# SSD decay factors in the even mixer: cumulative sums computed once, broadcast through DRAM, and combined per head in the exponential

A Trainium2 kernel in Tile, reviewed for correctness before it was run.

## The reference

~~~python
import math
import jax, jax.numpy as jnp
from jax import lax
import numpy as np
D_MODEL = 2048
BATCH = 1
SEQ = 256
DEPTH = 2
SB_HEADS = 8
SB_HEAD_DIM = 128
SB_WIDTH = SB_HEADS * SB_HEAD_DIM
Q_BLOCK = 128
SSM_HEAD_DIM = 64
SSM_INNER = D_MODEL // 2
SSM_HEADS = SSM_INNER // SSM_HEAD_DIM
SSM_GROUPS = 2
SSM_STATE = 128
SSM_CONV = 4
SSM_CHUNK = 128
CONV_DIM = SSM_INNER + 2 * SSM_GROUPS * SSM_STATE
D_IN_EVEN = 3 * SB_WIDTH + SSM_INNER + CONV_DIM + SSM_HEADS
MIX_WIDTH = SB_WIDTH + SSM_INNER
DIL_HEAD_DIM = 128
DIL_WIDTH = D_MODEL
DIL_HEADS = DIL_WIDTH // DIL_HEAD_DIM
DIL_PATTERNS = ((128, 1), (512, 4), (2048, 16))
DIL_BLOCK = 128
D_FF = 5632
FFN_CONV = 3
EPS = 1e-6
N_EVEN = (DEPTH + 1) // 2
N_ODD = DEPTH // 2
kernel_name = 'hybrid_stickbreak_ssd_dilated_convffn'
def rms_norm(x, w):
    xf = x.astype(jnp.float32)
    y = xf * lax.rsqrt(jnp.mean(xf * xf, axis=-1, keepdims=True) + EPS)
    return (y * w.astype(jnp.float32)).astype(x.dtype)
def causal_dwconv(x, w, b):
    K, C = w.shape
    y = lax.conv_general_dilated(x, w[:, None, :].astype(x.dtype), window_strides=(1,),
                                 padding=[(K - 1, 0)], dimension_numbers=('NWC', 'WIO', 'NWC'),
                                 feature_group_count=C)
    return y + b.astype(x.dtype)
def stick_breaking_attention(q, k, v):
    Bsz, T, H, Dh = q.shape
    nb = T // Q_BLOCK
    scale = Dh ** -0.5
    qb = q.reshape(Bsz, nb, Q_BLOCK, H, Dh).transpose(1, 0, 2, 3, 4)
    key_pos = jnp.arange(T)
    def block(args):
        qi, i = args
        z = jnp.einsum('bqhd,bkhd->bhqk', qi, k) * scale
        q_pos = i * Q_BLOCK + jnp.arange(Q_BLOCK)
        mask = key_pos[None, :] < q_pos[:, None]
        log_beta = jax.nn.log_sigmoid(z)
        log_keep = jnp.where(mask, log_beta - z, 0.0)
        later = lax.cumsum(log_keep, axis=3, reverse=True) - log_keep
        w = jnp.where(mask, jnp.exp(log_beta + later), 0.0)
        return jnp.einsum('bhqk,bkhd->bqhd', w, v)
    out = lax.map(block, (qb, jnp.arange(nb)))
    return out.transpose(1, 0, 2, 3, 4).reshape(Bsz, T, H, Dh)
def ssd_scan(x, dt, a, b_in, c_in):
    Bsz, T, H, P = x.shape
    G, N = b_in.shape[2], b_in.shape[3]
    R = H // G
    L = SSM_CHUNK
    C = T // L
    xdt = (x * dt[..., None]).reshape(Bsz, C, L, G, R, P)
    a_cs = jnp.cumsum((dt * a).reshape(Bsz, C, L, G, R), axis=2)
    bc = b_in.reshape(Bsz, C, L, G, N)
    cc = c_in.reshape(Bsz, C, L, G, N)
    seg = a_cs[:, :, :, None] - a_cs[:, :, None]
    causal = jnp.tril(jnp.ones((L, L), bool))[:, :, None, None]
    decay = jnp.exp(jnp.where(causal, seg, -jnp.inf))
    scores = jnp.einsum('bclgn,bcsgn->bclsg', cc, bc)
    y_diag = jnp.einsum('bclsgr,bcsgrp->bclgrp', scores[..., None] * decay, xdt)
    decay_to_end = jnp.exp(a_cs[:, :, -1:] - a_cs)
    states = jnp.einsum('bclgn,bclgr,bclgrp->bcgrpn', bc, decay_to_end, xdt)
    chunk_decay = jnp.exp(a_cs[:, :, -1])
    def step(h, inp):
        s_c, d_c = inp
        return h * d_c[..., None, None] + s_c, h
    h0 = jnp.zeros((Bsz, G, R, P, N), jnp.float32)
    _, prev = lax.scan(step, h0, (jnp.moveaxis(states, 1, 0), jnp.moveaxis(chunk_decay, 1, 0)))
    prev = jnp.moveaxis(prev, 0, 1)
    y_off = jnp.einsum('bclgn,bcgrpn,bclgr->bclgrp', cc, prev, jnp.exp(a_cs))
    return (y_diag + y_off).reshape(Bsz, T, H, P)
def even_mixer(hn, w_in, conv_w, conv_b, dt_bias, a_log, d_skip, ssm_norm_w, w_out):
    Bsz, T, _ = hn.shape
    f32 = jnp.float32
    proj = hn @ w_in
    cuts = [SB_WIDTH, 2 * SB_WIDTH, 3 * SB_WIDTH, 3 * SB_WIDTH + SSM_INNER,
            3 * SB_WIDTH + SSM_INNER + CONV_DIM]
    q, k, v, z, xbc, dt = jnp.split(proj, cuts, axis=-1)
    heads = lambda t: t.astype(f32).reshape(Bsz, T, SB_HEADS, SB_HEAD_DIM)
    o_a = stick_breaking_attention(heads(q), heads(k), heads(v)).reshape(Bsz, T, SB_WIDTH)
    xbc = jax.nn.silu(causal_dwconv(xbc, conv_w, conv_b)).astype(f32)
    xs, b_in, c_in = jnp.split(xbc, [SSM_INNER, SSM_INNER + SSM_GROUPS * SSM_STATE], axis=-1)
    dt = jax.nn.softplus(dt.astype(f32) + dt_bias.astype(f32))
    a = -jnp.exp(a_log.astype(f32))
    xs = xs.reshape(Bsz, T, SSM_HEADS, SSM_HEAD_DIM)
    y = ssd_scan(xs, dt, a, b_in.reshape(Bsz, T, SSM_GROUPS, SSM_STATE),
                 c_in.reshape(Bsz, T, SSM_GROUPS, SSM_STATE))
    y = y + d_skip.astype(f32)[:, None] * xs
    y = y.reshape(Bsz, T, SSM_INNER) * jax.nn.silu(z.astype(f32))
    o_b = rms_norm(y, ssm_norm_w)
    o = jnp.concatenate([o_a, o_b], axis=-1).astype(hn.dtype)
    return o @ w_out
def dilated_branch(q, k, v, window, dilation):
    Bsz, T, H, Dh = q.shape
    span = dilation * DIL_BLOCK
    T_pad = -(-T // span) * span
    M = T_pad // dilation
    nb = M // DIL_BLOCK
    reach = window // dilation
    def to_sub(t):
        t = jnp.pad(t, ((0, 0), (0, T_pad - T), (0, 0), (0, 0)))
        t = t.reshape(Bsz, M, dilation, H, Dh).transpose(0, 2, 1, 3, 4)
        return t.reshape(Bsz, dilation, nb, DIL_BLOCK, H, Dh)
    def with_prev(t):
        prev = jnp.pad(t, ((0, 0), (0, 0), (1, 0), (0, 0), (0, 0), (0, 0)))[:, :, :-1]
        return jnp.concatenate([prev, t], axis=3)
    def from_sub(t):
        rest = t.shape[4:]
        t = jnp.moveaxis(t.reshape((Bsz, dilation, M) + rest), 1, 2)
        return t.reshape((Bsz, T_pad) + rest)[:, :T]
    qs = to_sub(q)
    kb, vb = with_prev(to_sub(k)), with_prev(to_sub(v))
    s = jnp.einsum('brnqhe,brnkhe->brnhqk', qs, kb) * (Dh ** -0.5)
    qi = jnp.arange(DIL_BLOCK)[:, None]
    kj = jnp.arange(2 * DIL_BLOCK)[None, :]
    dist = qi + DIL_BLOCK - kj
    band = (dist >= 0) & (dist <= reach)
    mask = band[None] & ((jnp.arange(nb)[:, None, None] > 0) | (kj >= DIL_BLOCK)[None])
    s = jnp.where(mask[None, None, :, None], s, -jnp.inf)
    m = jnp.max(s, axis=-1, keepdims=True)
    p = jnp.exp(s - m)
    den = jnp.sum(p, axis=-1)
    o = jnp.einsum('brnhqk,brnkhe->brnqhe', p, vb) / jnp.swapaxes(den, -1, -2)[..., None]
    lse = jnp.swapaxes(m[..., 0] + jnp.log(den), -1, -2)
    return from_sub(o), from_sub(lse)
def dilated_mixture_attention(q, k, v):
    outs, lses = zip(*[dilated_branch(q, k, v, w, d) for (w, d) in DIL_PATTERNS])
    wts = jax.nn.softmax(jnp.stack(lses, 0), axis=0)
    return jnp.einsum('gbth,gbthe->bthe', wts, jnp.stack(outs, 0))
def odd_mixer(hn, w_in, w_out):
    Bsz, T, _ = hn.shape
    proj = (hn @ w_in).astype(jnp.float32)
    q, k, v = [t.reshape(Bsz, T, DIL_HEADS, DIL_HEAD_DIM) for t in jnp.split(proj, 3, axis=-1)]
    o = dilated_mixture_attention(q, k, v).reshape(Bsz, T, DIL_WIDTH).astype(hn.dtype)
    return o @ w_out
def conv_ffn(hn, w_gate, w_up, conv_w, conv_b, w_down):
    g = causal_dwconv(hn @ w_gate, conv_w, conv_b)
    return (jax.nn.silu(g) * (hn @ w_up)) @ w_down
def setup_inputs(seed: int = 0) -> dict:
    key = jax.random.key(seed)
    ks = iter(jax.random.split(key, 32))
    nrm = lambda shape, scale: jax.random.normal(next(ks), shape, jnp.float32) * scale
    gain = lambda shape: 1.0 + 0.02 * jax.random.normal(next(ks), shape, jnp.float32)
    dt0 = jnp.exp(jax.random.uniform(next(ks), (N_EVEN, SSM_HEADS), jnp.float32,
                                     math.log(1e-3), math.log(1e-1)))
    return {
        'x': nrm((BATCH, SEQ, D_MODEL), 1.0),
        'mix_norm_w': gain((DEPTH, D_MODEL)),
        'ffn_norm_w': gain((DEPTH, D_MODEL)),
        'final_norm_w': gain((D_MODEL,)),
        'ev_w_in': nrm((N_EVEN, D_MODEL, D_IN_EVEN), D_MODEL ** -0.5),
        'ev_conv_w': nrm((N_EVEN, SSM_CONV, CONV_DIM), SSM_CONV ** -0.5),
        'ev_conv_b': nrm((N_EVEN, CONV_DIM), 0.01),
        'ev_dt_bias': dt0 + jnp.log(-jnp.expm1(-dt0)),
        'ev_a_log': jnp.log(jax.random.uniform(next(ks), (N_EVEN, SSM_HEADS), jnp.float32, 1.0, 16.0)),
        'ev_d_skip': 1.0 + 0.1 * jax.random.normal(next(ks), (N_EVEN, SSM_HEADS), jnp.float32),
        'ev_ssm_norm_w': gain((N_EVEN, SSM_INNER)),
        'ev_w_out': nrm((N_EVEN, MIX_WIDTH, D_MODEL), MIX_WIDTH ** -0.5),
        'od_w_in': nrm((N_ODD, D_MODEL, 3 * DIL_WIDTH), D_MODEL ** -0.5),
        'od_w_out': nrm((N_ODD, DIL_WIDTH, D_MODEL), DIL_WIDTH ** -0.5),
        'ffn_w_gate': nrm((DEPTH, D_MODEL, D_FF), D_MODEL ** -0.5),
        'ffn_w_up': nrm((DEPTH, D_MODEL, D_FF), D_MODEL ** -0.5),
        'ffn_conv_w': nrm((DEPTH, FFN_CONV, D_FF), FFN_CONV ** -0.5),
        'ffn_conv_b': nrm((DEPTH, D_FF), 0.01),
        'ffn_w_down': nrm((DEPTH, D_FF, D_MODEL), D_FF ** -0.5),
    }
def reference(x, mix_norm_w, ffn_norm_w, final_norm_w, ev_w_in, ev_conv_w, ev_conv_b,
              ev_dt_bias, ev_a_log, ev_d_skip, ev_ssm_norm_w, ev_w_out, od_w_in, od_w_out,
              ffn_w_gate, ffn_w_up, ffn_conv_w, ffn_conv_b, ffn_w_down):
    h = x
    for layer in range(DEPTH):
        hn = rms_norm(h, mix_norm_w[layer])
        i = layer // 2
        if layer % 2 == 0:
            mix = even_mixer(hn, ev_w_in[i], ev_conv_w[i], ev_conv_b[i], ev_dt_bias[i],
                             ev_a_log[i], ev_d_skip[i], ev_ssm_norm_w[i], ev_w_out[i])
        else:
            mix = odd_mixer(hn, od_w_in[i], od_w_out[i])
        h = h + mix.astype(h.dtype)
        f = conv_ffn(rms_norm(h, ffn_norm_w[layer]), ffn_w_gate[layer], ffn_w_up[layer],
                     ffn_conv_w[layer], ffn_conv_b[layer], ffn_w_down[layer])
        h = h + f.astype(h.dtype)
    return rms_norm(h, final_norm_w)
_drawn_inputs = setup_inputs
def setup_inputs(seed=0):
    import zlib
    import numpy as np
    out = dict(_drawn_inputs(seed))
    spreads = {}
    factors = {'ffn_norm_w': 3.292,
     'final_norm_w': 2.863,
     'ev_conv_b': 6.533,
     'ev_ssm_norm_w': 4.587,
     'ffn_conv_b': 8.0}
    for name, (base, spread) in spreads.items():
        noise = np.random.default_rng([zlib.crc32(name.encode()), seed]).standard_normal(out[name].shape)
        drawn = base * np.exp(spread * noise) if base else spread * noise
        out[name] = __import__('jax').numpy.asarray(drawn.astype(out[name].dtype))
    for name, factor in factors.items():
        out[name] = (out[name] * factor).astype(out[name].dtype)
    return out
~~~

## The kernel before

This version passed the check below.

~~~python
from contextlib import ExitStack
import numpy as np
import concourse.bass as bass
import concourse.tile as tile
from concourse import mybir
from concourse._compat import with_exitstack
F32 = mybir.dt.float32
F32R = mybir.dt.float32r
I32 = mybir.dt.int32
AF = mybir.ActivationFunctionType
ALU = mybir.AluOpType
P = 128
T = 256
NT = T // P
D = 2048
KT = D // P
FF = 5632
FT = FF // P
CH = 4
SBH = 8
SBW = 1024
SSH = 16
SSP = 64
INNER = 1024
CONV = 1536
DILH = 16
EPS = 1e-6
ISD = 128.0 ** -0.5
NEG = -3.0e38
WN = 512
WG = D // WN
OUT_SHAPE = (NT, WG, P, WN)
_PAR = {}
_NPAR = 0
def _par(name, n):
    global _NPAR
    _PAR[name] = _NPAR
    _NPAR += n
_par("mixw", 2 * KT)
_par("ffnw", 2 * KT)
_par("ecw", 4 * 12)
_par("ecb", 12)
_par("ssmw", 8)
_par("dskip", 8)
_par("fcw", 2 * 3 * FT)
_par("fcb", 2 * FT)
_par("dtb", SSH)
_par("alog", SSH)
class Trunk:
    def __init__(self, ctx, tc, a):
        self.tc = tc
        self.nc = tc.nc
        self.a = a
        pool = lambda name, bufs, **kw: ctx.enter_context(tc.tile_pool(name=name, bufs=bufs, **kw))
        self.cst = pool("cst", 1)
        self.hp = pool("hp", 1)
        self.xp = pool("xp", KT)
        self.wraw = pool("wraw", 4)
        self.whl = pool("whl", 3)
        self.ev = pool("ev", 3)
        self.nrm = pool("nrm", 2)
        pool("gap", 1).tile([P, 48], F32, name="gap")
        self.acc = pool("acc", 4, space=bass.MemoryType.PSUM)
        self.aux = pool("aux", 4, space=bass.MemoryType.PSUM)
        self.n = 0
        self.bg = []
        self.last = None
    def nm(self, s):
        self.n += 1
        return f"{s}{self.n}"
    def phase(self):
        return self.tc.tile_pool(name=self.nm("ph"), bufs=2)
    def big(self, tag, bufs, dt=F32R):
        return self.ph.tile([P, 512], dt, tag=tag, name=self.nm(tag), bufs=bufs)
    def t256(self, name, bufs=2, w=T, dt=F32):
        return self.ph.tile([P, w], dt, tag=name, name=self.nm(name), bufs=bufs)
    def norm_tile(self, name, w=T):
        return self.nrm.tile([P, w], F32, tag=name, name=self.nm(name))
    def psum(self):
        return self.aux.tile([P, 512], F32, tag="aux", name=self.nm("aux"))
    def par(self, name, i, n=1):
        o = _PAR[name] + i
        return self.params[:, o : o + n]
    def prep(self, src, pieces=1, between=None, apart=False, off=48):
        nc = self.nc
        ch, ncol = src.shape[-2:]
        n = ch * ncol
        raw = self.wraw.tile([P, CH * 272], F32, tag="raw", name=self.nm("raw"))[:, :n]
        hl = self.whl.tile([P, CH * 544], F32R, tag="hl", name=self.nm("hl"))
        raw = raw.rearrange("p (c n) -> p c n", n=ncol)
        if apart:
            both = hl = tuple(
                hl[:, o : o + n].rearrange("p (c n) -> p c n", n=ncol) for o in (48, 48 + n + 16)
            )
        else:
            off = min(off, CH * 544 - 2 * n)
            hl = hl[:, off : off + 2 * n].rearrange("p (c t n) -> p c t n", t=2, n=ncol)
            both = (hl[:, :, 0], hl[:, :, 1])
        n = ch // pieces
        parts = [slice(i * n, (i + 1) * n) for i in range(pieces)]
        for i, s in enumerate(parts):
            nc.sync.dma_start(raw[:, s], src[:, s])
            if between is not None:
                between(i)
        for s in parts:
            hi, lo = both[0][:, s], both[1][:, s]
            nc.scalar.copy(hi, raw[:, s])
            nc.vector.tensor_tensor(lo, raw[:, s], hi.bitcast(F32), ALU.subtract)
        return hl
    def log_exp(self):
        with self.tc.issue_after(self.last.ins):
            self.last = self.nc.scalar.preload_act_table_set("natural_log_exp_and_others")
    def exp(self, *args, **kw):
        with self.tc.issue_after(self.last.ins):
            return self.nc.scalar.activation(*args, **kw)
    def banks(self, pool):
        return [pool.tile([P, 512], F32, tag=pool.name, name=self.nm("acc")) for _ in range(2)]
    def chan(self, accs, hl, xs, k0, start, stop):
        for nt in range(2):
            for k in range(CH):
                for w in range(2):
                    n = (2 - w) * T
                    self.nc.tensor.matmul(
                        accs[nt][:, :n], hl[w][:, k, nt * P : (nt + 1) * P], xs[k0 + k][:, :n],
                        start=start and k == w == 0, stop=stop and w == 1 and k == CH - 1,
                    )
    def tok(self, accs, hl, xs, k0, start, stop):
        mm = self.nc.tensor.matmul
        ncol = hl.shape[-1]
        part = lambda x, p, tt: x[:, p * T + tt * P : p * T + (tt + 1) * P]
        for tt in range(NT):
            if ncol == T:
                both = lambda k: mm(
                    accs[tt], part(xs[k0 + k], 0, tt), hl[:, k].rearrange("p t n -> p (t n)"),
                    start=start and k == 0, stop=stop and k == CH - 1,
                )
                for k in range(CH - 1):
                    both(k)
                for k in range(CH):
                    mm(accs[tt][:, :T], part(xs[k0 + k], 1, tt), hl[:, k, 0, :], start=False, stop=False)
                both(CH - 1)
            else:
                for n, (p, w) in enumerate(((0, 0), (1, 0), (0, 1))):
                    for k in range(CH):
                        mm(
                            accs[tt][:, :ncol], part(xs[k0 + k], p, tt), hl[:, k, w, :],
                            start=start and n == k == 0, stop=stop and n == 2 and k == CH - 1,
                        )
    def products(self, jobs, xs, order=None, late=False):
        state = [None] * len(jobs)
        waiting = []
        def chunk(i, ci):
            kind, panel, done = jobs[i]
            od = order or range(panel.shape[0])
            if ci == 0:
                state[i] = self.banks(self.aux if late and i == 2 else self.acc)
            if late and i == ci == 0:
                hl = self.prep(panel[od[ci]], CH, xs.load)
            else:
                hl = self.prep(panel[od[ci]], apart=kind == self.chan)
            kind(state[i], hl, xs, od[ci] * CH, ci == 0, ci == len(od) - 1)
            if waiting and i == 2 and ci:
                waiting.pop(0)()
            if ci == len(od) - 1:
                if late and i < 2:
                    waiting.append(lambda: done(state[i]))
                else:
                    done(state[i])
            self.tick()
        n = [j[1].shape[0] for j in jobs]
        for ci in range(n[0]):
            chunk(0, ci)
            chunk(1, ci)
        for i in range(2, len(jobs)):
            for ci in range(n[i]):
                chunk(i, ci)
    def tick(self):
        for g in list(self.bg):
            if next(g, self) is self:
                self.bg.remove(g)
    def total(self, acc):
        nc = self.nc
        t = self.ev.tile([P, T], F32, tag="ev", name=self.nm("ev"))
        nc.scalar.copy(t, acc[:, T:])
        nc.vector.tensor_tensor(t, acc[:, :T], t, ALU.add)
        return t
    def padded(self, n, count):
        out = [self.t256(f"pad{i}", 1, n + T) for i in range(count)]
        for t in out:
            self.nc.gpsimd.memset(t[:, :n], 0.0)
        return out
    def rsqrt(self, y, x, w):
        nc = self.nc
        v = nc.vector
        t = self.norm_tile("nt", w)
        v.tensor_scalar(t.bitcast(I32), x.bitcast(I32), 1, None, ALU.logical_shift_right)
        v.tensor_scalar(y.bitcast(I32), t.bitcast(I32), -1.0, 1597463007.0, ALU.mult, ALU.add)
        v.tensor_scalar(x, x, -0.5, None, ALU.mult)
        for _ in range(3):
            v.tensor_tensor(t, y, y, ALU.mult)
            v.tensor_tensor(t, t, x, ALU.mult)
            v.scalar_tensor_tensor(y, t, 1.5, y, ALU.add, ALU.mult)
    def stats(self, sums, inv):
        nc = self.nc
        ps = self.psum()
        for tt in range(NT):
            for i, s in enumerate(sums):
                nc.tensor.matmul(
                    ps[:, tt : tt + 1], s[:, tt * P : (tt + 1) * P], inv[:, 0:1],
                    start=i == 0, stop=i == len(sums) - 1,
                )
        ms = self.norm_tile("ms", NT)
        nc.vector.tensor_scalar(ms, ps[:, :NT], EPS, None, ALU.add)
        col = self.norm_tile("rcol", NT)
        self.rsqrt(col, ms, NT)
        yield col
        pb = self.psum()
        for tt in range(NT):
            nc.tensor.matmul(
                pb[:, tt * P : (tt + 1) * P], col[:, tt : tt + 1].broadcast_to([P, P]), self.ident, start=True, stop=True
            )
        bc = self.norm_tile("rbc")
        nc.scalar.copy(bc, pb[:, :T])
        yield bc
    def token_scale(self, sums, wait, gap):
        for _ in range(wait):
            yield
        st = self.stats(sums, self.invd)
        self.rcol = next(st)
        for _ in range(gap):
            yield
        self.rbc = next(st)
    def square(self, sums, src, alone):
        nc = self.nc
        if alone:
            t = self.nrm.tile([P, T], F32, tag=f"sum{len(sums)}", name=self.nm("sum"), bufs=1)
            nc.scalar.activation(t, src, AF.Square)
            sums.append(t)
        else:
            sq = self.nrm.tile([P, T], F32, tag="sq", name=self.nm("sq"), bufs=4)
            nc.scalar.activation(sq, src, AF.Square)
            nc.gpsimd.tensor_tensor(sums[-1], sums[-1], sq, ALU.add)
    def split_scaled(self, src, w):
        nc = self.nc
        x = self.xp.tile([P, 512], F32R, tag="x", name=self.nm("x"))
        nc.scalar.activation(x[:, :T], src, AF.Copy, scale=w)
        nc.vector.scalar_tensor_tensor(x[:, T:], src, w, x[:, :T].bitcast(F32), ALU.mult, ALU.subtract)
        return x
    def split2(self, src, hi, lo):
        nc = self.nc
        nc.scalar.copy(hi, src)
        nc.vector.tensor_tensor(lo, src, hi.bitcast(F32), ALU.subtract)
    def split(self, src, x):
        self.split2(src, x[:, :T], x[:, T:])
    def project(self, panels, xs, normw, order=None):
        nc = self.nc
        sums = []
        out = []
        def done(g):
            def f(accs):
                for nt, acc in enumerate(accs):
                    kt = 2 * g + nt
                    h = self.h[kt]
                    nc.vector.tensor_tensor(h, acc[:, T:], h, ALU.add)
                    nc.vector.tensor_tensor(h, acc[:, :T], h, ALU.add)
                    out.append(self.split_scaled(h, normw(kt)))
                    self.square(sums, h, kt == 0)
            return f
        self.products([(self.chan, panels[g], done(g)) for g in range(KT // 2)], xs, order)
        return out, sums
    def turn(self):
        for _ in range(12):
            yield
        for g in range(WG):
            for tt in range(NT):
                ps = self.psum()
                block = self.hq[g][:, :, tt * P : (tt + 1) * P]
                for i in range(4):
                    self.nc.tensor.transpose(ps[:, i * P : (i + 1) * P], block[:, i], self.ident)
                self.nc.scalar.copy(block, ps.rearrange("p (i c) -> p i c", c=P))
                yield
                yield
                yield
                yield
    def wide(self, acc, hl, xs, k0, tt, start, stop):
        part = lambda x, p: x[:, p * T + tt * P : p * T + (tt + 1) * P]
        ch = hl.shape[1]
        for n, (p, w) in enumerate(((0, 0), (1, 0), (0, 1))):
            for k in range(ch):
                self.nc.tensor.matmul(
                    acc, part(xs[k0 + k], p), hl[:, k, w, :],
                    start=start and n == k == 0, stop=stop and n == 2 and k == ch - 1,
                )
    def finish(self, panels, xs, out):
        nc = self.nc
        v = nc.vector
        ss = self.norm_tile("ss", NT * WG)
        ys = []
        n = panels.shape[1]
        ch = panels.shape[-2]
        def done(g, tt, acc):
            h = self.hq[g][:, :, tt * P : (tt + 1) * P]
            a4 = acc.rearrange("p (i c) -> p i c", c=P)
            v.tensor_tensor(h, a4, h, ALU.add)
            nc.scalar.activation(a4, h, AF.Square, accum_out=ss[:, tt * WG + g : tt * WG + g + 1])
            y = self.xp.tile([P, WN], F32R, tag="x", name=self.nm("x")).bitcast(F32)
            v.tensor_tensor(
                y.rearrange("p (i c) -> p i c", c=P), h,
                self.finw[:, g * WN : (g + 1) * WN].rearrange("p (i c) -> p i c", c=P), ALU.mult,
            )
            ys.append(y)
        def norm(tt):
            s = lambda g: ss[:, tt * WG + g : tt * WG + g + 1]
            last = s(WG - 1)
            part = self.norm_tile("fp", 1)
            v.tensor_scalar(part, s(0), 1.0 / D, EPS, ALU.mult, ALU.add)
            for g in range(1, WG - 1):
                v.scalar_tensor_tensor(part, s(g), 1.0 / D, part, ALU.mult, ALU.add)
            half = self.norm_tile("fh", 1)
            v.tensor_scalar(half, part, -0.5, None, ALU.mult)
            r, t, m = (self.norm_tile(n, 1) for n in ("fr", "ft", "fm"))
            self.exp(r, last, AF.Ln, bias=part, scale=1.0 / D)
            self.exp(r, r, AF.Exp, scale=-0.5)
            v.scalar_tensor_tensor(m, last, -0.5 / D, half, ALU.mult, ALU.add)
            v.scalar_tensor_tensor(t, r, m, r, ALU.mult, ALU.mult)
            v.scalar_tensor_tensor(r, t, 1.5, r, ALU.add, ALU.mult)
            for g in range(WG):
                y = ys[NT * g + tt]
                if g == 2:
                    nc.scalar.activation(y, y, AF.Copy, scale=r)
                    nc.scalar.dma_start(out[tt, g], y)
                else:
                    v.tensor_scalar(y, y, r, None, ALU.mult)
                    nc.sync.dma_start(out[tt, g], y)
        held = []
        for g in range(WG):
            accs = self.banks(self.acc)
            for ci in range(n):
                hl = self.prep(panels[g, ci], off=0)
                if g == 1 and ci == 0:
                    self.log_exp()
                if g == WG - 1 and ci >= n - 3:
                    held.append((hl, ci))
                    continue
                for tt in range(NT):
                    self.wide(accs[tt], hl, xs, ci * ch, tt, ci == 0, ci == n - 1)
                self.tick()
            for tt in range(NT):
                for hl, ci in held:
                    self.wide(accs[tt], hl, xs, ci * ch, tt, False, ci == n - 1)
                done(g, tt, accs[tt])
                if held:
                    norm(tt)
    def ffn(self, l, xs, sums, normw, out=None):
        nc = self.nc
        act = [self.big("act", FT) for _ in range(FT)]
        if out is not None:
            self.finw = self.t256("finw", 1, D)
            nc.sync.dma_start(self.finw, self.a["finw"])
            self.bg.append(self.turn())
        self.bg.append(self.token_scale(sums, 2, 2))
        gpad = self.padded(2, 3)
        sil = {}
        def gate(g):
            def f(accs):
                for nt, acc in enumerate(accs):
                    j = 2 * g + nt
                    gp = gpad[j % 3]
                    nc.vector.tensor_tensor(gp[:, 2:], self.total(acc), self.rbc, ALU.mult)
                    c = self.t256("cv", 4)
                    w = lambda i: self.par("fcw", (l * 3 + i) * FT + j)
                    nc.scalar.activation(c, gp[:, 2:], AF.Copy, scale=w(2))
                    nc.vector.scalar_tensor_tensor(c, gp[:, 1 : T + 1], w(1), c, ALU.mult, ALU.add)
                    nc.vector.scalar_tensor_tensor(c, gp[:, :T], w(0), c, ALU.mult, ALU.add)
                    self.last = nc.scalar.activation(c, c, AF.Silu, bias=self.par("fcb", l * FT + j))
                    nc.gpsimd.tensor_tensor(c, c, self.rbc, ALU.mult)
                    sil[j] = c
            return f
        def up(g):
            def f(accs):
                for nt, acc in enumerate(accs):
                    j = 2 * g + nt
                    u = self.total(acc)
                    nc.vector.tensor_tensor(u, u, sil.pop(j), ALU.mult)
                    self.split(u, act[j])
            return f
        jobs = []
        for g in range(FT // 2):
            jobs.append((self.chan, self.a["wg"][l, g], gate(g)))
            jobs.append((self.chan, self.a["wu"][l, g], up(g)))
        self.products(jobs, xs)
        if out is not None:
            return self.finish(self.a["wd1"], act, out)
        return self.project(self.a["wd0"], act, normw)
    def stick(self, q, k, v, o):
        nc = self.nc
        W = 2 * (T + P)
        yield
        e = self.t256("sbe", 1, W)
        sp = self.t256("sbs", 1, W)
        parts = (slice(0, 2 * T), slice(2 * T, W))
        za, zb = self.psum(), self.psum()
        zs = (za, zb[:, :T])
        for i in range(2):
            nc.tensor.matmul(za[:, i * T : (i + 1) * T], k[i][:, :P], q[i], start=True, stop=True)
            nc.tensor.matmul(zb[:, i * P : (i + 1) * P], k[i][:, P:], q[i][:, P:], start=True, stop=True)
        for z, s in zip(zs, parts):
            nc.scalar.activation(e[:, s], z, AF.Abs)
        self.exp(e, e, AF.Exp, scale=-1.0)
        self.exp(e, e, AF.Ln, bias=1.0)
        for z, s in zip(zs, parts):
            nc.vector.scalar_tensor_tensor(sp[:, s], z, 0.0, e[:, s], ALU.max, ALU.add)
            nc.vector.tensor_tensor(e[:, s], z, sp[:, s], ALU.subtract)
        lb = e
        two = lambda t, s, c: t[:, s].rearrange("p (i c) -> p i c", c=c)
        m = self.lt.unsqueeze(1).broadcast_to([P, 2, P])
        def mask(t):
            for d in (two(t, parts[0], T)[:, :, :P], two(t, parts[1], P)):
                nc.gpsimd.tensor_tensor(d, d, m, ALU.mult)
        mask(sp)
        hi = self.t256("sbh", 1, W, F32R)
        lo = self.t256("sbl", 1, W, F32R)
        nc.scalar.copy(hi, sp)
        nc.vector.tensor_tensor(lo, sp, hi.bitcast(F32), ALU.subtract)
        yield
        yield
        yield
        yield
        la, lp = self.psum(), self.psum()[:, :T]
        late = two(la, parts[0], T)[:, :, P:]
        for n, x in enumerate((hi, lo)):
            nc.tensor.matmul(la, self.gtr, x[:, parts[0]], start=n == 0, stop=False)
            nc.tensor.matmul(lp, self.gtr, x[:, parts[1]], start=n == 0, stop=n == 1)
        for n, x in enumerate((hi, lo)):
            nc.tensor.matmul(late, self.onesr, two(x, parts[1], P), start=False, stop=n == 1)
        for l, s in zip((la, lp), parts):
            nc.vector.tensor_tensor(lb[:, s], lb[:, s], l, ALU.subtract)
        self.exp(lb, lb, AF.Exp)
        mask(lb)
        while not v:
            yield
        yield
        yield
        for i in range(2):
            op = self.psum()
            hs = slice(i * P, (i + 1) * P)
            nc.tensor.matmul(op[:, :T], v[0][:, hs], lb[:, i * T : (i + 1) * T], start=True, stop=False)
            nc.tensor.matmul(op[:, P:T], v[1][:, hs], two(lb, parts[1], P)[:, i], start=False, stop=True)
            self.split(op[:, :T], o[i])
    def dilated(self, q, k, v, o):
        nc = self.nc
        W = T + P
        yield
        t = self.t256("das", 2, 2 * W)
        mx = self.t256("dam", 2, 8)
        t3 = t.rearrange("p (i c) -> p i c", c=W)
        for i in range(2):
            s = self.psum()
            nc.tensor.matmul(s[:, :P], q[i][:, :P], k[i][:, :P], start=True, stop=True)
            nc.tensor.matmul(s[:, P:W], q[i][:, P:], k[i], start=True, stop=True)
            nc.vector.tensor_tensor(t3[:, i], s[:, :W], self.dbias, ALU.add)
        parts = (slice(0, P), slice(P, W))
        for b, s in enumerate(parts):
            nc.vector.reduce_max(mx[:, 2 * b : 2 * b + 2], t3[:, :, s], axis=mybir.AxisListType.X, negate=True)
        for b, s in enumerate(parts):
            for i in range(2):
                j = 2 * b + i
                nc.scalar.activation(
                    t3[:, i, s], t3[:, i, s], AF.Exp, bias=mx[:, j : j + 1], accum_out=mx[:, 4 + j : 5 + j]
                )
        nc.vector.reciprocal(mx[:, 4:], mx[:, 4:])
        for b, s in enumerate(parts):
            r = mx[:, 4 + 2 * b : 6 + 2 * b].unsqueeze(2).broadcast_to([P, 2, s.stop - s.start])
            nc.vector.tensor_tensor(t3[:, :, s], t3[:, :, s], r, ALU.mult)
        yield
        yield
        pw = self.t256("dap", 2, 2 * W)
        for i in range(2):
            pt = self.psum()
            for b in range(3):
                nc.tensor.transpose(pt[:, b * P : (b + 1) * P], t3[:, i, b * P : (b + 1) * P], self.ident)
            nc.scalar.copy(pw[:, i * W : (i + 1) * W], pt[:, :W])
        while not v:
            yield
        yield
        for i in range(2):
            op = self.psum()
            b = pw[:, i * W : (i + 1) * W]
            hs = slice(i * P, (i + 1) * P)
            nc.tensor.matmul(op[:, :T], v[0][:, hs], b[:, :T], start=True, stop=False)
            nc.tensor.matmul(op[:, P:T], v[1][:, hs], b[:, T:], start=False, stop=True)
            self.split(op[:, :T], o[i])
    def odd(self, xs, sums, normw):
        self.bg.append(self.token_scale(sums, 2, 2))
        o = [self.big("o", KT) for _ in range(KT)]
        jobs = []
        for p in range(DILH // 2):
            jobs += self.heads(self.a["wod"], 3 * p, self.dilated, o[2 * p : 2 * p + 2])
        self.products(jobs, xs)
        return self.project(self.a["wodo"], o, normw)
    def heads(self, panels, g, attend, o, v=None):
        nc = self.nc
        q, k = [], []
        jobs = []
        if v is None:
            v = []
            jobs.append((self.tok, panels[g + 2], self.values(v)))
        def qdone(accs):
            for acc in accs:
                t = self.t256("q")
                nc.vector.scalar_tensor_tensor(t, self.total(acc), ISD, self.rbc, ALU.mult, ALU.mult)
                q.append(t)
        def kdone(accs):
            for acc in accs:
                t = self.t256("k")
                nc.vector.tensor_tensor(t, self.total(acc), self.rbc, ALU.mult)
                k.append(t)
            self.bg.append(attend(q, k, v, o))
        return [(self.chan, panels[g], qdone), (self.chan, panels[g + 1], kdone)] + jobs
    def values(self, out):
        nc = self.nc
        def f(accs):
            for tt, acc in enumerate(accs):
                v = self.t256("v")
                r = self.rcol[:, tt : tt + 1]
                nc.scalar.activation(v, acc[:, T:], AF.Copy, scale=r)
                nc.vector.scalar_tensor_tensor(v, acc[:, :T], r, v, ALU.mult, ALU.add)
                out.append(v)
        return f
    def even(self, xs, sums, normw):
        nc = self.nc
        o = [self.big("o", KT) for _ in range(KT)]
        self.bg.append(self.token_scale(sums, 7, 1))
        v0 = []
        dt = self.t256("dt", 1, NT * SSH)
        def v0done(accs):
            for tt, acc in enumerate(accs):
                v = self.t256("v")
                r = self.rcol[:, tt : tt + 1]
                nc.scalar.activation(v, acc[:, :T], AF.Copy, scale=r)
                v0.append(v)
                nc.vector.scalar_tensor_tensor(
                    dt[:, tt * SSH : (tt + 1) * SSH], acc[:, T : T + SSH], r, self.par("dtb", 0, SSH), ALU.mult, ALU.add,
                )
            self.bg.append(self.decays(dt))
        cpad = self.padded(3, 2)
        self.conv, self.zs = conv, zs = [], []
        def convdone(g):
            def f(accs):
                pair = self.big("ssd", 14, F32)
                for nt, acc in enumerate(accs):
                    j = 2 * g + nt
                    cp = cpad[j % 2]
                    nc.vector.tensor_tensor(cp[:, 3:], self.total(acc), self.rbc, ALU.mult)
                    c = self.t256("cv", 3)
                    w = lambda i: self.par("ecw", i * 12 + j)
                    nc.scalar.activation(c, cp[:, 3:], AF.Copy, scale=w(3))
                    for i in (2, 1, 0):
                        nc.vector.scalar_tensor_tensor(c, cp[:, i : i + T], w(i), c, ALU.mult, ALU.add)
                    dst = pair[:, nt * T : (nt + 1) * T]
                    nc.scalar.activation(dst, c, AF.Silu, bias=self.par("ecb", j))
                    conv.append(dst)
                if g == 5:
                    self.bg.append(self.ssd(dt, o))
            return f
        def zdone(accs):
            pair = self.big("ssd", 14, F32)
            for nt, acc in enumerate(accs):
                c = self.total(acc)
                nc.vector.tensor_tensor(c, c, self.rbc, ALU.mult)
                dst = pair[:, nt * T : (nt + 1) * T]
                self.last = nc.scalar.activation(dst, c, AF.Silu)
                zs.append(dst)
            if len(zs) == 8:
                self.log_exp()
        wev = self.a["wev"]
        jobs = [(self.tok, self.a["wv0"][0], v0done)]
        jobs += [(self.chan, wev[g], convdone(g)) for g in range(6)]
        jobs += [(self.chan, wev[6 + g], zdone) for g in range(4)]
        jobs += self.heads(wev, 10, self.stick, o[:2], v0)
        for p in range(1, SBH // 2):
            jobs += self.heads(wev, 9 + 3 * p, self.stick, o[2 * p : 2 * p + 2])
        self.products(jobs, xs, late=True)
        return self.project(self.a["wevo"], o, normw, order=[2, 3, 0, 1])
    def decays(self, dt):
        nc = self.nc
        v = nc.vector
        W = NT * SSH
        e = self.t256("s0", 1, W)
        nc.scalar.activation(e, dt, AF.Abs)
        nc.scalar.activation(e, e, AF.Exp, scale=-1.0)
        r = self.t256("s1", 1, W)
        v.tensor_scalar(r, e, 2.0, None, ALU.add)
        v.reciprocal(r, r)
        v.tensor_tensor(e, e, r, ALU.mult)
        s2 = self.t256("s2", 1, W)
        v.tensor_tensor(s2, e, e, ALU.mult)
        v.tensor_scalar(r, s2, 1.0 / 17.0, None, ALU.mult)
        for i in range(15, 1, -2):
            v.scalar_tensor_tensor(r, r, 1.0 / i, s2, ALU.add, ALU.mult)
        v.tensor_scalar(e, e, 2.0, None, ALU.mult)
        v.scalar_tensor_tensor(e, r, 1.0, e, ALU.add, ALU.mult)
        v.scalar_tensor_tensor(dt, dt, 0.0, e, ALU.max, ALU.add)
        ea = self.t256("s3", 1, SSH)
        nc.scalar.activation(ea, self.par("alog", 0, SSH), AF.Exp)
        dta = self.t256("s4", 1, W)
        for c in range(NT):
            h = slice(c * SSH, (c + 1) * SSH)
            v.scalar_tensor_tensor(dta[:, h], dt[:, h], -1.0, ea, ALU.mult, ALU.mult)
        dth = self.t256("s8", 1, W, F32R)
        dtl = self.t256("s9", 1, W, F32R)
        self.split2(dta, dth, dtl)
        self.dta = [t.rearrange("p (c h) -> p h c", h=SSH) for t in (dth.bitcast(F32), dtl.bitcast(F32))]
        for _ in range(10):
            yield
        ps = self.psum()[:, :SSH]
        nc.tensor.matmul(ps, self.gt, dta[:, :SSH], start=True, stop=True)
        self.rest = self.t256("s5", 1, SSH)
        v.tensor_copy(self.rest, ps)
    def ssd(self, dt, o):
        nc = self.nc
        v = nc.vector
        conv = self.conv
        xdt = []
        for tt in range(NT):
            for g in range(2):
                ps = self.psum()
                for i in range(4):
                    nc.tensor.transpose(
                        ps[:, i * P : (i + 1) * P], conv[4 * g + i][:, tt * P : (tt + 1) * P], self.ident
                    )
                t = self.big("ssd", 14, F32)
                h0 = tt * SSH + 8 * g
                v.tensor_tensor(
                    t.rearrange("p (h c) -> p h c", c=SSP), ps.rearrange("p (h c) -> p h c", c=SSP),
                    dt[:, h0 : h0 + 8].unsqueeze(2).broadcast_to([P, 8, SSP]), ALU.mult,
                )
                xdt.append(t)
                yield
        W = 3 * P
        sc = []
        for g in range(2):
            b, cc = conv[8 + g], conv[10 + g]
            ps = self.psum()
            nc.tensor.matmul(ps[:, :T], b[:, :P], cc, start=True, stop=True)
            nc.tensor.matmul(ps[:, T:W], b[:, P:], cc[:, P:], start=True, stop=True)
            t = self.t256("sc", 2, W)
            nc.scalar.copy(t[:, P:T], ps[:, P:T])
            diag = lambda t: t[:, :W].rearrange("p (b c) -> p b c", c=P)[:, 0:3:2, :]
            v.tensor_tensor(diag(t), diag(ps), self.le.unsqueeze(1).broadcast_to([P, 2, P]), ALU.mult)
            sc.append(t)
        while len(self.zs) < SSH // 2:
            yield
        sums = []
        ys = []
        for j in range(SSH // 2):
            g = j // 4
            two = slice(2 * j, 2 * j + 2)
            parts = []
            for n, part in enumerate(self.dta):
                t = self.t256(f"da{n}", 1, 512, F32R)
                nc.gpsimd.tensor_tensor(
                    t.rearrange("p (i c l) -> p i c l", c=NT, l=P),
                    part[:, two, :].unsqueeze(3).broadcast_to([P, 2, NT, P]),
                    self.le.unsqueeze(1).unsqueeze(1).broadcast_to([P, 2, NT, P]), ALU.mult,
                )
                parts.append(t)
            yield
            sa, sb = self.psum(), self.psum()[:, :T]
            for n, t in enumerate(parts):
                later = t.rearrange("p (i c l) -> p i c l", c=NT, l=P)[:, :, 1, :]
                nc.tensor.matmul(sa, self.gtr, t, start=n == 0, stop=n == 1)
                nc.tensor.matmul(sb.rearrange("p (i l) -> p i l", l=P), self.onesr, later, start=n == 0, stop=n == 1)
            ex = self.t256("ex", 1, 2 * W)
            ex4 = ex.rearrange("p (i b l) -> p i b l", b=3, l=P)
            self.exp(ex4[:, :, 0:3:2, :], sa.rearrange("p (i c l) -> p i c l", c=NT, l=P), AF.Exp)
            for i in range(2):
                h = 2 * j + i
                self.exp(
                    ex4[:, i, 1, :], sb[:, i * P : (i + 1) * P], AF.Exp, bias=self.rest[:, h : h + 1]
                )
            ex3 = ex.rearrange("p (i c) -> p i c", c=W)
            v.tensor_tensor(ex3, ex3, sc[g].unsqueeze(1).broadcast_to([P, 2, W]), ALU.mult)
            yield
            yield
            yield
            yp = self.psum()
            for i in range(2):
                h = 2 * j + i
                hs = slice((h % 8) * SSP, (h % 8 + 1) * SSP)
                y = yp[i * SSP : (i + 1) * SSP, :T]
                nc.tensor.matmul(y, xdt[g][:, hs], ex3[:, i, :T], start=True, stop=False)
                nc.tensor.matmul(y[:, P:], xdt[2 + g][:, hs], ex3[:, i, T:], start=False, stop=True)
            y = conv[j]
            v.scalar_tensor_tensor(y, y, self.par("dskip", j), yp[:, :T], ALU.mult, ALU.add)
            v.tensor_tensor(y, y, self.zs[j], ALU.mult)
            self.square(sums, y, j == 0)
            ys.append(y)
        yield
        yield
        st = self.stats(sums, self.invi)
        next(st)
        yield
        yield
        rbc = next(st)
        for j in range(8):
            t = self.t256("cv", 3)
            v.scalar_tensor_tensor(t, ys[j], self.par("ssmw", j), rbc, ALU.mult, ALU.mult)
            self.split(t, o[SBH + j])
            if j % 4 == 3:
                yield
    def run(self, out):
        nc = self.nc
        a = self.a
        self.hq = [self.hp.tile([P, 4, T], F32, tag=f"h{k}", name=f"h{k}") for k in range(WG)]
        self.h = [self.hq[k // 4][:, k % 4] for k in range(KT)]
        first = self.cst.tile([P, KT], F32, name="first")
        self.params = self.cst.tile([P, _NPAR], F32, name="params")
        consts = self.cst.tile([P, 4 * P + T + P], F32, name="consts")
        self.ident, self.le, self.gt, self.lt = (consts[:, i * P : (i + 1) * P] for i in range(4))
        self.dbias = consts[:, 4 * P :]
        self.ones = self.cst.tile([P, P], F32, name="ones")
        nc.gpsimd.memset(self.ones, 1.0)
        nc.gpsimd.dma_start(first, a["params"][:, :KT])
        self.gtr = self.cst.tile([P, P], F32R, name="gtr")
        self.onesr = self.cst.tile([P, P], F32R, name="onesr")
        self.invd = self.cst.tile([P, 2], F32, name="invd")
        nc.scalar.activation(self.invd, self.ones[:, :2], AF.Copy, scale=1.0 / D)
        self.invi = self.cst.tile([P, 2], F32, name="invi")
        nc.gpsimd.memset(self.invi, 1.0 / INNER)
        sums = []
        trunk = self
        class Input:
            def __init__(self):
                self.tiles = {}
            def load(self, k):
                nc.sync.dma_start(trunk.h[k], a["x"][k])
                self.tiles[k] = trunk.split_scaled(trunk.h[k], first[:, k : k + 1])
            def __getitem__(self, k):
                return self.tiles[k]
        xs = Input()
        def loader():
            for c in range(KT // CH):
                yield
                if c + 1 < KT // CH:
                    for k in range((c + 1) * CH, (c + 2) * CH):
                        xs.load(k)
                if c == 3:
                    nc.sync.dma_start(consts, a["consts"])
                    nc.sync.dma_start(self.params, a["params"])
                for k in range(c * CH, (c + 1) * CH):
                    self.square(sums, self.h[k], k == 0)
                yield
            for t, src in ((self.gtr, self.gt), (self.onesr, self.ones)):
                nc.scalar.copy(t, src)
        self.bg.append(loader())
        ffnw = lambda l: lambda k: self.par("ffnw", l * KT + k)
        for step in (
            lambda x, s: self.even(x, s, ffnw(0)),
            lambda x, s: self.ffn(0, x, s, lambda k: self.par("mixw", KT + k)),
            lambda x, s: self.odd(x, s, ffnw(1)),
        ):
            with self.phase() as self.ph:
                xs, sums = step(xs, sums)
        with self.phase() as self.ph:
            self.ffn(1, xs, sums, None, out)
@with_exitstack
def trunk_kernel(ctx, tc, args, out):
    Trunk(ctx, tc, args).run(out)
def _panels(w, groups, width=256, ch=CH):
    k = w.shape[0]
    v = w.reshape(k // (ch * P), ch, P, w.shape[1])
    return np.ascontiguousarray(np.stack([v[..., g : g + width] for g in groups]).transpose(0, 1, 3, 2, 4))
def _cols(w):
    return np.ascontiguousarray(w).reshape(-1, P).T
def _consts():
    i = np.arange(P)
    r, c = i[:, None], i[None, :]
    t = np.arange(T)[:, None]
    s = np.arange(T)[None, :]
    seen = ((t >= s) & (t - s <= 128)).astype(np.int64)
    for dil in (4, 16):
        seen += (t >= s) & ((t - s) % dil == 0)
    with np.errstate(divide="ignore"):
        bias = np.where(seen > 0, np.log(np.maximum(seen, 1)), NEG)
    return np.concatenate(
        [r == c, r <= c, r > c, r < c, bias[:P, :P], bias[P:]], axis=1
    ).astype(np.float32)
def _layout(x, mix_norm_w, ffn_norm_w, final_norm_w, ev_w_in, ev_conv_w, ev_conv_b, ev_dt_bias, ev_a_log,
            ev_d_skip, ev_ssm_norm_w, ev_w_out, od_w_in, od_w_out, ffn_w_gate, ffn_w_up, ffn_conv_w,
            ffn_conv_b, ffn_w_down):
    f = lambda v: np.asarray(v)
    win = f(ev_w_in)[0]
    rows = lambda v: np.broadcast_to(f(v).reshape(1, -1), (P, SSH))
    params = np.concatenate(
        [_cols(f(mix_norm_w)), _cols(f(ffn_norm_w)), _cols(f(ev_conv_w)[0]),
         _cols(f(ev_conv_b)), _cols(f(ev_ssm_norm_w)), _cols(np.repeat(f(ev_d_skip)[0], SSP)),
         _cols(f(ffn_conv_w)), _cols(f(ffn_conv_b)), rows(ev_dt_bias), rows(ev_a_log)], axis=1)
    xbc0 = 3 * SBW + INNER
    v0 = np.concatenate([win[:, 2 * SBW : 2 * SBW + T], win[:, xbc0 + CONV :]], axis=1)
    ev = [xbc0 + T * g for g in range(6)] + [3 * SBW + T * g for g in range(4)]
    ev += [0, SBW]
    for p in range(1, 4):
        ev += [T * p, SBW + T * p, 2 * SBW + T * p]
    od = [s + T * p for p in range(8) for s in (0, D, 2 * D)]
    every = lambda w: np.stack([_panels(m, range(0, m.shape[1], 256)) for m in f(w)])
    return {
        "x": np.ascontiguousarray(f(x)[0].T).reshape(KT, P, T),
        "params": params,
        "consts": _consts(),
        "wv0": _panels(v0, [0], T + SSH),
        "wev": _panels(win, ev),
        "wevo": every(ev_w_out)[0],
        "wod": _panels(f(od_w_in)[0], od),
        "wodo": every(od_w_out)[0],
        "wg": every(ffn_w_gate),
        "wu": every(ffn_w_up),
        "wd0": _panels(f(ffn_w_down)[0], range(0, D, T)),
        "wd1": _panels(f(ffn_w_down)[1], range(0, D, WN), WN, 2),
        "finw": np.broadcast_to(f(final_norm_w).reshape(1, D), (P, D)),
    }
def _unlay(y):
    return np.ascontiguousarray(y.transpose(0, 2, 1, 3)).reshape(1, T, D)
def kernel(**inputs):
    import concourse.bacc as _bacc
    from concourse.bass_utils import run_bass_kernel_spmd as _run
    nc = _bacc.Bacc("TRN2", target_bir_lowering=False, num_devices=1, dynamic_dma_scratch_size=4096)
    arrays, args = {}, {}
    for name, a in _layout(**inputs).items():
        a = np.ascontiguousarray(a)
        arrays[f"in_{name}"] = a
        args[name] = nc.dram_tensor(f"in_{name}", a.shape, mybir.dt.from_np(a.dtype), kind="ExternalInput").ap()
    out = nc.dram_tensor("out_0", OUT_SHAPE, F32, kind="ExternalOutput").ap()
    with tile.TileContext(nc) as tc:
        trunk_kernel(tc, args, out)
    r = _run(nc, [arrays], core_ids=[0])
    y = r.results[0]["out_0"]
    return _unlay(y)
~~~

## The change

The change removes the masked Pool products and the two large matmul groups that rebuilt every segment sum for each pair of heads. `decays` now forms the inclusive cumulative sums once, as columns (negated) and as rows, and spreads the rows over all partitions through a small DRAM tile. `ssd` then gets each 128 by 128 decay block from one ScalarE `Exp`, with the row as input and the column as per-partition bias. A `min` with 1 fused into the score multiply bounds the half of each diagonal block that the causal mask discards.

~~~diff
--- before.py
+++ after.py
@@ -56,8 +56,9 @@
         self.hp = pool("hp", 1)
         self.xp = pool("xp", KT)
         self.wraw = pool("wraw", 4)
         self.whl = pool("whl", 3)
+        self.dram = pool("dram", 1, space=bass.MemoryType.DRAM)
         self.ev = pool("ev", 3)
         self.nrm = pool("nrm", 2)
         pool("gap", 1).tile([P, 48], F32, name="gap")
         self.acc = pool("acc", 4, space=bass.MemoryType.PSUM)
@@ -606,18 +607,27 @@
         dta = self.t256("s4", 1, W)
         for c in range(NT):
             h = slice(c * SSH, (c + 1) * SSH)
             v.scalar_tensor_tensor(dta[:, h], dt[:, h], -1.0, ea, ALU.mult, ALU.mult)
-        dth = self.t256("s8", 1, W, F32R)
-        dtl = self.t256("s9", 1, W, F32R)
-        self.split2(dta, dth, dtl)
-        self.dta = [t.rearrange("p (c h) -> p h c", h=SSH) for t in (dth.bitcast(F32), dtl.bitcast(F32))]
         for _ in range(10):
             yield
-        ps = self.psum()[:, :SSH]
-        nc.tensor.matmul(ps, self.gt, dta[:, :SSH], start=True, stop=True)
-        self.rest = self.t256("s5", 1, SSH)
-        v.tensor_copy(self.rest, ps)
+        ps = self.psum()
+        nc.tensor.matmul(ps[:, :W], self.le, dta, start=True, stop=True)
+        nc.tensor.matmul(ps[:, W : W + SSH], self.gt, dta[:, :SSH], start=True, stop=True)
+        pr = self.psum()
+        nc.tensor.matmul(pr[:W, :P], dta, self.le, start=True, stop=True)
+        self.sums = self.t256("s8", 1, W + SSH)
+        v.tensor_scalar(self.sums[:, :W], ps[:, :W], -1.0, None, ALU.mult)
+        v.tensor_copy(self.sums[:, W:], ps[:, W : W + SSH])
+        rows = self.ph.tile([W, P], F32, tag="s9", name=self.nm("s9"), bufs=1)
+        nc.scalar.copy(rows, pr[:W, :P])
+        back = self.dram.tile([W, P], F32, name="rows")
+        nc.scalar.dma_start(back, rows)
+        self.rows = self.t256("sr", 1, W * P)
+        n = W * P // 4
+        for i in range(4):
+            part = back[i * W // 4 : (i + 1) * W // 4].rearrange("r l -> (r l)")
+            nc.gpsimd.dma_start(self.rows[:, i * n : (i + 1) * n], part.unsqueeze(0).broadcast_to([P, n]))
     def ssd(self, dt, o):
         nc = self.nc
         v = nc.vector
         conv = self.conv
@@ -654,34 +664,17 @@
         sums = []
         ys = []
         for j in range(SSH // 2):
             g = j // 4
-            two = slice(2 * j, 2 * j + 2)
-            parts = []
-            for n, part in enumerate(self.dta):
-                t = self.t256(f"da{n}", 1, 512, F32R)
-                nc.gpsimd.tensor_tensor(
-                    t.rearrange("p (i c l) -> p i c l", c=NT, l=P),
-                    part[:, two, :].unsqueeze(3).broadcast_to([P, 2, NT, P]),
-                    self.le.unsqueeze(1).unsqueeze(1).broadcast_to([P, 2, NT, P]), ALU.mult,
-                )
-                parts.append(t)
-            yield
-            sa, sb = self.psum(), self.psum()[:, :T]
-            for n, t in enumerate(parts):
-                later = t.rearrange("p (i c l) -> p i c l", c=NT, l=P)[:, :, 1, :]
-                nc.tensor.matmul(sa, self.gtr, t, start=n == 0, stop=n == 1)
-                nc.tensor.matmul(sb.rearrange("p (i l) -> p i l", l=P), self.onesr, later, start=n == 0, stop=n == 1)
             ex = self.t256("ex", 1, 2 * W)
-            ex4 = ex.rearrange("p (i b l) -> p i b l", b=3, l=P)
-            self.exp(ex4[:, :, 0:3:2, :], sa.rearrange("p (i c l) -> p i c l", c=NT, l=P), AF.Exp)
             for i in range(2):
                 h = 2 * j + i
-                self.exp(
-                    ex4[:, i, 1, :], sb[:, i * P : (i + 1) * P], AF.Exp, bias=self.rest[:, h : h + 1]
-                )
+                for n, (c, col) in enumerate(((0, h), (1, 2 * SSH + h), (1, SSH + h))):
+                    row = (c * SSH + h) * P
+                    at = i * W + n * P
+                    self.exp(ex[:, at : at + P], self.rows[:, row : row + P], AF.Exp, bias=self.sums[:, col : col + 1])
             ex3 = ex.rearrange("p (i c) -> p i c", c=W)
-            v.tensor_tensor(ex3, ex3, sc[g].unsqueeze(1).broadcast_to([P, 2, W]), ALU.mult)
+            v.scalar_tensor_tensor(ex3, ex3, 1.0, sc[g].unsqueeze(1).broadcast_to([P, 2, W]), ALU.min, ALU.mult)
             yield
             yield
             yield
             yp = self.psum()
~~~

## The check

The check is the build for the chip, then a run in the instruction-level simulator with its race detector on. The run must end, and the outputs must be finite and agree with the reference within bounds. The ways it can end:

A. it passes
B. a data race: two accesses to the same memory (SBUF, PSUM or DRAM) that nothing orders, a PSUM bank conflict among them
C. a semaphore race: a wait that different increments can meet, or an increment or clear that is not ordered with a wait and can change what the wait sees
D. deadlock or hang: instructions wait on each other for ever, whether the build finds the cycle, the simulator stops, or the run times out
E. NaN or inf turns up in an output or on the way
F. wrong values: finite, but they differ from the reference by more than the check allows
G. a read of memory that was never written or still holds another tile's data, or an access out of bounds
H. the build refuses the kernel: no space, an operand or instruction that the hardware rules do not allow, or a check of the builder such as low-precision accumulation
I. the chip stops the program with an error

## The review, before the run

**Index algebra: safe.** `matmul(ps[:, :W], self.le, dta)` gives the sum over k<=m, the inclusive cumulative sum by column `c*SSH+h`. The `gt` product gives the remainder of chunk 0. `matmul(pr[:W, :P], dta, self.le)` gives the same sums as 32 rows.

In `ssd` the three blocks are chunk 0 diagonal (`col = h`), cross block (`2*SSH + h = W + h`, the remainder) and chunk 1 diagonal (`SSH + h`). That matches the layout of `sc`, and `row = (c*SSH+h)*P` matches the layout of `back`.

**PSUM: safe.** The two groups in `ps` both start and stop at once on disjoint columns, so a second clear of the written bits loses nothing. `pr` is another bank. Two aux tiles are taken and drained straight away, and each head pair now takes one bank where it took three.

**DRAM round trip: safe.** `nc.scalar.dma_start(back, rows)` writes all 32 x 128 words. Four Pool DMAs read 8 rows each, 1024 words, and together fill all 4096 columns of `self.rows`. `back` is a pool tile, so the read after write is tracked. Each DMA has 128 rows of 4 KiB, which is modest even for the 4096-byte scratch.

**SBUF space: worked out.** The permanent pools come to about 111,040 bytes per partition. The even phase becomes about 108,990: `sr` adds 16,384, and `da0` and `da1` give back 4,096. The total is about 220,030. The last FFN phase already needed about 216,600 and built. The Trainium skill's SBUF page gives 224 KiB active; less the 4 KiB scratch that is 225,280, so about 5 KiB remains.

**Ordering at trace time: safe.** `decays` finishes tracing during job 4, while `ssd` starts after job 6 and reads `self.rows` only after the z jobs. One yield fewer per pair only brings the `o` writes forward. `ex` has one slot, but each pair's exponentials follow the previous pair's matmuls through tracked dependencies. No other code uses `self.sums` or `self.rows`; the local `sums` list is separate.

**Numerics, kept half: probably fine.** A difference of two fp32 sums of size 100 to 300 carries about 1e-5 to 3e-5 of error in the exponent. The reference subtracts fp32 cumulative sums too.

**Numerics, discarded half: the least trusted place.** The old code multiplied by `le` before the matmul, so each exponent was a sum of nonpositive terms. The new line is `self.exp(ex[:, at : at + P], self.rows[:, row : row + P], AF.Exp, bias=self.sums[:, col : col + 1])`, with no mask in front. On a diagonal block with s > l the exponent is `a_cs[l] - a_cs[s]`, which is positive and grows with distance.

The inputs give its size. The raw dt projection has a standard deviation near 1. `dt0` is log-uniform in 0.001 to 0.1, and the rate is uniform in 1 to 16. Mean dt is about 1.4 to 1.65 times `dt0`. With `dt0` = 0.08 and rate 10, the sum over 127 steps is about 127 x 0.12 x 10 = 150. fp32 `exp` overflows above 88.7. Roughly one head in eight crosses that, so among 16 heads at least one very probably writes +inf into `ex`.

The next line, `v.scalar_tensor_tensor(ex3, ex3, 1.0, sc[g]..., ALU.min, ALU.mult)`, turns inf into 1 and then multiplies by a masked 0. No NaN follows and the output should be right. But the clamp comes after the overflow. If the simulator requires every instruction's result to be finite, the run stops at the `Exp`. The kernel elsewhere uses `NEG = -3.0e38` where -inf would have worked, and keeps a leftover `np.errstate(divide="ignore")` beside it. That suggests infinities have been refused here before.

Chances: A 0.35, B 0.02, C 0.01, D 0.02, E 0.52, F 0.03, G 0.01, H 0.03, I 0.01.

Forecast: E

## The result

The version produced NaN or inf.

~~~text
NonfiniteError: dt.float32@sr140_865_set+768:[[4096, 128], [1, 128]]_acted has 24 nonfinite elements, 0.146484375%
~~~

## The repair

A later version passed the same check. Against the failing version:

~~~diff
--- before.py
+++ after.py
@@ -666,14 +666,19 @@
         for j in range(SSH // 2):
             g = j // 4
             ex = self.t256("ex", 1, 2 * W)
+            ex4 = ex.rearrange("p (i b l) -> p i b l", b=3, l=P)
+            row = lambda c, h: self.rows[:, (c * SSH + h) * P : (c * SSH + h + 1) * P]
             for i in range(2):
                 h = 2 * j + i
-                for n, (c, col) in enumerate(((0, h), (1, 2 * SSH + h), (1, SSH + h))):
-                    row = (c * SSH + h) * P
-                    at = i * W + n * P
-                    self.exp(ex[:, at : at + P], self.rows[:, row : row + P], AF.Exp, bias=self.sums[:, col : col + 1])
+                for c in range(NT):
+                    col = self.sums[:, c * SSH + h : c * SSH + h + 1]
+                    v.tensor_scalar(ex4[:, i, 2 * c], row(c, h), col, 0.0, ALU.add, ALU.min)
+            self.exp(ex4[:, :, 0:3:2, :], ex4[:, :, 0:3:2, :], AF.Exp)
+            for i in range(2):
+                h = 2 * j + i
+                self.exp(ex4[:, i, 1, :], row(1, h), AF.Exp, bias=self.sums[:, 2 * SSH + h : 2 * SSH + h + 1])
             ex3 = ex.rearrange("p (i c) -> p i c", c=W)
-            v.scalar_tensor_tensor(ex3, ex3, 1.0, sc[g].unsqueeze(1).broadcast_to([P, 2, W]), ALU.min, ALU.mult)
+            v.tensor_tensor(ex3, ex3, sc[g].unsqueeze(1).broadcast_to([P, 2, W]), ALU.mult)
             yield
             yield
             yield
~~~

## Why

The fault is the unmasked, unbounded exponent in the new loop of `ssd`: `self.exp(ex[:, at : at + P], self.rows[:, row : row + P], AF.Exp, bias=self.sums[:, col : col + 1])`. The row supplies the cumulative sum `a_cs[l]` along the free dimension. The bias supplies `-a_cs[s]` on partition s. On a diagonal block the exponent is therefore `a_cs[l] - a_cs[s]`.

Every term `dt * a` is negative. For s <= l, the half that is kept, the exponent is at most zero apart from rounding. For s > l it is positive and grows with the distance. fp32 `exp` overflows above about 88.7.

The old code could not reach this. It multiplied the terms by `self.le` before the matmul, so each exponent was a sum of non-positive terms.

The tool message can be placed. The tile is `self.rows`, made by `self.t256("sr", 1, W * P)`, with 4096 columns. The pattern covers 128 partitions by 128 columns at element 768, and 768 is 6 x 128. With `row = (c * SSH + h) * P` that is c = 0, h = 6: trip j = 3, i = 0, n = 0, a diagonal block.

The count also fits. A bad value in the broadcast row would spoil all 128 partitions, and a bad bias would spoil a whole row of 128 elements. 24 of 16,384 is neither. A corner triangle of side six has 21 elements and one of side seven has 28. So 24 elements look like the corner with the largest s - l, where the exponent has only just passed the limit.

The clamp `v.scalar_tensor_tensor(ex3, ex3, 1.0, ..., ALU.min, ALU.mult)` comes too late. It stands after the `Exp` instructions of the pair and would read infinities already formed.

Three parts of the repair matter:

- `v.tensor_scalar(ex4[:, i, 2 * c], row(c, h), col, 0.0, ALU.add, ALU.min)` adds the column on VectorE and bounds the exponent at zero. This is the cure: no positive exponent reaches the `Exp`, and every result lies between 0 and 1, up to the table's error. On the kept half the clamp changes nothing but rounding above zero.
- `self.exp(ex4[:, :, 0:3:2, :], ex4[:, :, 0:3:2, :], AF.Exp)` follows the clamp and takes no bias, since the sum is already formed. Covering four blocks in one instruction is a matter of cost, not of the fault.
- The cross block keeps its bias and needs no clamp: `row(1, h)` and the remainder of chunk 0 are both sums of non-positive terms.

The return from `scalar_tensor_tensor` to `tensor_tensor` only drops a bound that is no longer needed. The `row` lambda and the `ex4` view are naming.

The evidence does not settle whether the failing version would have given correct outputs had it run on, nor which later blocks overflow as well.

## On a chip

Probably harmless on a chip: `min` should turn an overflowed factor into 1, and the score it multiplies is an exact zero on the discarded half, because `ssd` multiplies the diagonal blocks by `self.le`. This rests on the code alone and was not run; no page gives the table's result for a large finite input to `exp`, or VectorE's `min` of infinity and 1. What the run shows is the checker's objection.

## The review in hindsight

The forecast was right and named the instruction, the discarded half and the late clamp. The deciding step was to compare where the mask stood before and after: "The old code multiplied by `le` before the matmul", against an `Exp` with "no mask in front". It then put numbers on the exponent and set them against 88.7.

The estimate of about 150 was an example for a chosen steep head, and the run does not contradict it. The instruction that stopped the run had only 24 bad elements, so its largest exponent was probably only just past the limit.

One point was looser. The review drew its support for intermediate results being checked from `NEG = -3.0e38` and an `np.errstate`, although ending E of the printed check already names NaN or inf "in an output or on the way". That left 0.35 on a pass.

Nothing in the runs contradicts the places closed as safe. The repair keeps the DRAM round trip, the `sr` tile and the differences of cumulative sums, and it passed.

## What to carry to other kernels

When a masked sum is replaced by a difference of cumulative sums, work out the sign and size of the exponent on the half that the mask discards, not only on the half that is kept. A clamp or mask meant to prevent the overflow must stand before the `exp`: one placed after it, or a later multiply by zero, does not stop the overflow from being formed, and a run that inspects intermediate results ends there. When a tool reports a count and an offset, divide them out: here the offset gave the head and chunk, and the count ruled out a bad row or a bad bias.
